# Hybrid layer: chunked state-space scan and gated causal attention, merged and projected

A Trainium2 kernel in Tile, and a series of changes to it. Each change is traced through the code, then its result is given.

The kernel normalises a 1024 by 1024 input, turns it into high and low F32R operands, and computes its input projections, except the one by `wdf`, as pairs of column blocks, each pair in seven block products. `Stream` holds these products as a list of steps and gives them out in halves, so that they run between the pieces of other generators: `dt_and_f`, the state-space scan `ssd`, its norm `gate_and_norm`, and the attention generators `scores` and `outputs`. Matmuls and transposes keep program order through `mm` and `turn`, while VectorE, ScalarE, GpSimd and the DMA queues are ordered by tracked reads and writes of tiles. Tiles rotate through the slots of their tag, and intermediate rows pass between phases through DRAM tensors such as `zg_dram`, `ys_dram` and `ms_dram`. From the last attention outputs on, both branches are multiplied by their output weights, gated, added and passed through the last projection.

## The inputs

The reference program's inputs, by name, type and shape:

~~~text
x: float32 [1, 1024, 1024]
pre_norm_g: float32 [1, 1024]
w_in: float32 [1, 1024, 9248]
conv_w: float32 [1, 4, 2048]
conv_b: float32 [1, 2048]
dt_bias: float32 [1, 16]
a_log: float32 [1, 16]
d_skip: float32 [1, 16]
ssm_norm_g: float32 [1, 1024]
fgate_b: float32 [1, 16]
w_branch_ssm: float32 [1, 1024, 1024]
w_branch_att: float32 [1, 1024, 1024]
w_out: float32 [1, 1024, 1024]
post_norm_g: float32 [1, 1024]
~~~

## The kernel

This version passes the check below. Parts that the changes do not touch are left out, as marked.

~~~python
import itertools
from contextlib import ExitStack
import concourse.bass as bass
from concourse import mybir
from concourse._compat import with_exitstack
from concourse.masks import make_identity
F32 = mybir.dt.float32
F32R = mybir.dt.float32r
BF16 = mybir.dt.bfloat16
AF = mybir.ActivationFunctionType
ALU = mybir.AluOpType
AX = mybir.AxisListType
PSUM = bass.MemoryType.PSUM
P = 128
T = 1024
D = 1024
NK = D // P
KH = NK // 2
NT = T // P
HALF = 512
NG = 4
HEADS = 16
EPS = 1e-6
NEG = -1.0e30
OFF_Z, OFF_X, OFF_DT = 0, 1024, 3072
OFF_B, OFF_C = 2048, 2560
OFF_Q, OFF_K, OFF_V, OFF_F = 3088, 4112, 5136, 6160
OFF_ZA, OFF_GS, OFF_GA = 6176, 7200, 8224
# ... lines 29 to 42 left out
_COLS = _unit_columns()
_UNIT = {key: i for i, key in enumerate(_COLS)}
# ... lines 45 to 58 left out
def _chain(*gens):
    for g in gens:
        yield from g
def _run(gen):
    for _ in gen:
        pass
def half(ch):
    return slice(ch * HALF, (ch + 1) * HALF)
@with_exitstack
def hybrid_layer(ctx: ExitStack, tc, a, out):
    nc = tc.nc
    const = ctx.enter_context(tc.tile_pool(name="const", bufs=1))
    gp = ctx.enter_context(tc.tile_pool(name="gp", bufs=4))
    ident = const.tile([P, P], F32, name="ident")
    make_identity(nc, ident)
    onesr = const.tile([P, P], F32R, name="onesr")
    ones = onesr.bitcast(F32)
    nc.vector.memset(ones, 1.0)
    tri = const.tile([P, P], F32, name="tri")
    nc.gpsimd.affine_select(tri, ones, [[1, P]], ALU.is_ge, 0.0, base=0, channel_multiplier=-1)
    stri = const.tile([P, P], F32, name="stri")
    nc.gpsimd.affine_select(stri, ones, [[-1, P]], ALU.is_gt, 0.0, base=0, channel_multiplier=1)
    cst = const.tile([P, 128], F32, name="cst")
    nc.scalar.dma_start(cst, a["cst"])
    cw = cst[:, 0:64].rearrange("p (i j) -> p i j", j=4)
    cb = cst[:, 64:80]
    preg = cst[:, 80:88]
    ng = cst[:, 88:96]
    dsk = cst[:, 96:104]
    alog = cst[:, 104:120]
    bdf = cst[0:32, 120:121]
    epst = const.tile([P, 1], F32, name="epst")
    nc.vector.memset(epst, EPS)
    warm = const.tile([P, 1], F32, name="warm")
    nc.scalar.activation(warm, epst, AF.Sqrt)
    eps4 = const.tile([P, 1], F32, name="eps4")
    nc.vector.memset(eps4, 4.0 * EPS)
    nc.vector.tensor_scalar(cst[:, 0:80], cst[:, 0:80], 0.5, None, ALU.mult)
    f_dram = tc.dram_tile([HEADS, T], F32, name="f_dram")
    st_dram = tc.dram_tile([NK, 4, T], F32, name="st_dram")
# ... lines 99 to 112 left out
    ms_dram = tc.dram_tile([NK, P, T], F32, name="ms_dram")
    def mm(*args, **kw):
        return tc.keep_in_program_order(nc.tensor.matmul(*args, **kw))
    def turn(out_, in_, idn=ident):
        return tc.keep_in_program_order(nc.tensor.transpose(out_, in_, idn))
    def small(name="th"):
        return gp.tile([P, HALF], F32, tag="th", name=name)
    nfcol = const.tile([P, NT, HEADS], F32, name="nfcol")
    phase_a = ExitStack()
    wp = phase_a.enter_context(tc.tile_pool(name="wp", bufs=1))
    pj = phase_a.enter_context(tc.tile_pool(name="pj", bufs=1, space=PSUM))
    second = ExitStack()
    pjx = second.enter_context(tc.tile_pool(name="pjx", bufs=1, space=PSUM, side="right"))
    xp = phase_a.enter_context(tc.tile_pool(name="xp", bufs=1))
    XOPS = ("b11", "b21", "-b22", "t1", "-t2", "t3", "t4")
    xop = {
        n: tuple(xp.tile([P, KH, HALF], F32R, name=f"x{i}{part}") for part in "hl") for i, n in enumerate(XOPS)
    }
    def column_halves(key):
        if key[0] == "v":
            quad, j = divmod(key[1], 2)
            return [a["wv"][quad, h][:, :, j * P : (j + 1) * P] for h in range(2)]
        u = a["wu"][_UNIT[key]]
        return [u[:, 0:KH, :], u[:, KH:NK, :]]
    class Pair:
        def __init__(self, keys, handlers):
            self.keys, self.handlers = keys, handlers
            self.raw, self.op, self.s = {}, {}, {}
        def load(self, names):
            for n in names:
                t = wp.tile([P, KH, P], F32, tag="raw", bufs=6, name="raw")
                nc.sync.dma_start(t, column_halves(self.keys[int(n[1]) - 1])[int(n[2]) - 1])
                self.raw[n] = t
        def split(self, which, src):
            op = wp.tile([P, 2, KH, P], F32R, tag="wop", bufs=4, name="wop")
# ... lines 148 to 150 left out
        def total(self, x, y):
            t = wp.tile([P, KH, P], F32, tag="sum", bufs=2, name="sum")
            nc.vector.tensor_tensor(t, x, y, ALU.add)
            return t
        def prepare(self, which):
# ... lines 156 to 171 left out
            elif which == 3:
                self.split(3, self.s2)
        def matmuls(self, ps, which, x, first):
            op = self.op.pop(which)
            xh, xl = xop[x]
# ... lines 177 to 184 left out
        def keep(self, ps):
            s = wp.tile([P, HALF], F32, tag="s", bufs=3, name="s")
            with tc.high_priority():
                nc.scalar.activation(s, ps, AF.Copy)
            return s
        def give(self, unit, ch, ps, s=None, how=None):
            dst, post = self.handlers[unit]
            d = dst(ch)
# ... lines 193 to 202 left out
        def do(self, which):
            if which == 1:
                self.b = self.bank.tile([P, HALF], F32, tag="b", bufs=1, name="pb")
                yield from self.matmuls(self.b, 1, "b11", True)
                self.k1 = self.keep(self.b)
            elif which == 2:
                ps = pj.tile([P, HALF], F32, tag="d", bufs=1, name="pd")
# ... lines 210 to 214 left out
            elif which == 5:
                self.c = pj.tile([P, HALF], F32, tag="c", bufs=1, name="pc")
# ... lines 217 to 226 left out
    class Stream:
        def __init__(self, pairs, double):
            self.pairs = pairs
            for n, p in enumerate(pairs):
                p.bank = pjx if n < double and n % 2 else pj
            p, q, r = pairs[0:3]
            self.steps = [(p, 1), (p, 2), (q, 1), (q, 2)] + [(p, n) for n in (6, 5, 7, 4, 3)]
            self.steps += [(q, 6), (q, 5), (q, 7), (r, 1), (q, 4), (q, 3)]
            for n in range(2, len(pairs)):
                p, nxt = pairs[n], pairs[n + 1] if n + 1 < len(pairs) else None
                early = [(nxt, 1)] if n + 1 < double else []
                late = [(nxt, 1)] if n + 1 >= double and nxt is not None else []
                self.steps += [(p, 2), (p, 6), (p, 5), (p, 7)] + early + [(p, 4), (p, 3)] + late
            self.double = pairs[double:]
            self.at = 0
# ... lines 242 to 250 left out
        def prepare(self, p, which):
# ... lines 252 to 255 left out
            if which == 4 and i + 2 < len(self.pairs):
                self.pairs[i + 2].load(("a11", "a12"))
        def after(self, halves, fn):
            self.waiting.append([halves, fn])
        def half(self):
            if self.run is None:
                if self.at == len(self.steps):
                    return False
                if self.at + 3 < len(self.steps):
                    self.prepare(*self.steps[self.at + 3])
                p, which = self.steps[self.at]
                self.run = p.do(which)
                next(self.run)
            else:
                for _ in self.run:
                    pass
                self.run = None
                self.at += 1
            for w in self.waiting:
                w[0] -= 1
            for w in [w for w in self.waiting if w[0] <= 0]:
                self.waiting.remove(w)
                w[1]()
            return True
        def halves(self, n):
            for _ in range(n):
                self.half()
                if self.run is None and self.at and self.at < len(self.steps):
                    p, which = self.steps[self.at - 1]
                    if which == 7 and p in self.double:
                        return
        def until(self, pair):
            last = max(n for n, (p, _) in enumerate(self.steps) if p is pair)
            while self.at <= last:
                self.half()
        def beside(self, gen):
            for n in gen:
                self.halves(n)
    def tanh_gate(dram, i):
        t = {}
        def dst(ch):
            t[ch] = small()
            return t[ch]
        def post(ch):
            nc.scalar.activation(t[ch], t[ch], AF.Tanh, scale=0.5)
            nc.sync.dma_start(dram[i, :, half(ch)], t[ch])
        return dst, post
    def silu_gate(dram, i):
        t = {}
        def dst(ch):
            t[ch] = small()
            return t[ch]
        def post(ch):
            th = small()
            nc.scalar.activation(th, t[ch], AF.Tanh, scale=0.5)
            nc.vector.scalar_tensor_tensor(th, th, 1.0, t[ch], ALU.add, ALU.mult)
            nc.sync.dma_start(dram[i, :, half(ch)], th)
        return dst, post
    def parts(hdram, ldram, i, scale):
        t = {}
        def dst(ch):
            t[ch] = small()
            return t[ch]
# ... lines 319 to 326 left out
    def dt_and_f():
        def rows(tag, bufs):
            t = sp.tile([P, 4, P], F32, tag=tag, bufs=bufs, name="rows")
            return t.rearrange("p a b -> p (a b)")[0:HEADS, :]
        pair = [
            sp.tile([P, 4, P], F32, tag="csb", bufs=2, name="t").rearrange("p a b -> p (a b)") for _ in range(2)
# ... lines 333 to 336 left out
        ea = sp.tile([P, HEADS], F32, name="ea")
        nc.scalar.activation(ea, alog, AF.Exp)
        pt = pp.tile([P, HALF], F32, tag="tr", bufs=2, name="pt_df")
        for c in range(NT):
            turn(
                pt[:, c * 32 : (c + 1) * 32], dft[c // 4][0:32, (c % 4) * P : (c % 4 + 1) * P], ident[0:32, 0:32]
            )
        nc.vector.tensor_copy(u, pt[:, 0 : NT * 32].rearrange("p (c h) -> p c h", c=NT))
        yield 2
        nc.vector.scalar_tensor_tensor(w, u, -1.0, u, ALU.mult, ALU.max)
        nc.scalar.activation(w, w, AF.Exp, scale=-1.0)
        nc.vector.tensor_scalar(zz, w, 2.0, None, ALU.add)
        nc.vector.reciprocal(zz, zz)
        nc.vector.tensor_tensor(zz, zz, w, ALU.mult)
        nc.vector.tensor_tensor(z2, zz, zz, ALU.mult)
        yield 2
        nc.vector.tensor_scalar(w, z2, 1.0 / 17.0, 1.0 / 15.0, ALU.mult, ALU.add)
        for n in (13, 11, 9, 7, 5, 3, 1):
            nc.vector.tensor_tensor(w, w, z2, ALU.mult)
            nc.vector.tensor_scalar(w, w, 1.0 / n, None, ALU.add)
        nc.vector.tensor_tensor(w, w, zz, ALU.mult)
        yield 4
        nc.vector.tensor_scalar(z2[:, :, 0:16], u[:, :, 0:16], 0.0, None, ALU.max)
        nc.vector.tensor_scalar(z2[:, :, 16:32], u[:, :, 16:32], 0.0, None, ALU.min)
        nc.vector.scalar_tensor_tensor(
            dtn[:, :, 0:16], w[:, :, 0:16], 2.0, z2[:, :, 0:16], ALU.mult, ALU.add
        )
        nc.vector.scalar_tensor_tensor(
            dtn[:, :, 16:32], w[:, :, 16:32], -2.0, z2[:, :, 16:32], ALU.mult, ALU.add
        )
        nc.vector.scalar_tensor_tensor(
# ... lines 368 to 371 left out
        pe_ = pp.tile([P, HALF], F32, tag="tr", bufs=2, name="pt_te")
# ... lines 373 to 378 left out
        for ch in range(2):
            csr = rows("m4", 2)
            pc = pp.tile([P, HALF], F32, tag="tr", bufs=2, name="pt_cs")
# ... lines 382 to 387 left out
        for ch in range(2):
            pf = pp.tile([P, HALF], F32, tag="tr", bufs=2, name="pt_f")
# ... lines 390 to 404 left out
        pt = pp.tile([P, HALF], F32, tag="tr", bufs=2, name="pt_nf")
# ... lines 406 to 411 left out
    def conv(g, name, tile_idx):
        st = {"have": set()}
        def dst(ch):
            if "u" not in st:
                st["u"] = sp.tile([P, T + 4], F32, tag="u", bufs=2, name="u")
                nc.vector.memset(st["u"][:, 0:3], 0.0)
            return st["u"][:, 3 + ch * HALF : 3 + (ch + 1) * HALF]
        def chunk(ch):
            if name not in groups[g]:
                tag = name[0:2] if name[0] == "x" else name
                groups[g][name] = sp.tile([P, T], F32, tag=tag, bufs=2 if name[0] == "x" else 1, name=name)
# ... lines 423 to 442 left out
    def values(i):
# ... lines 444 to 447 left out
        def turned_values(ch):
            tr = pp.tile([P, HALF], F32, tag="tr", bufs=2, name="tr_v")
# ... lines 450 to 454 left out
        def post(ch):
            stream.after(2, lambda: turned_values(ch))
        return dst, post
    def ssd(g):
# ... lines 459 to 461 left out
        def first(c):
            cs = slice(c * P, (c + 1) * P)
            s = at[c]
            csb = s["csb"] = sp.tile([P, 4, P], F32, tag="csb", bufs=2, name="csb")
            nc.sync.dma_start(csb, cs_dram[hs, cs].unsqueeze(0).to_broadcast([P, 4, P]))
            tr = pp.tile([P, HALF], F32, tag="tr", bufs=2, name="tr")
            turn(tr[:, 0:P], xs[0][:, cs])
            turn(tr[:, P : 2 * P], xs[1][:, cs])
            if c < NT - 1:
                turn(tr[:, 2 * P : 3 * P], bt[:, cs])
            mm(tr[:, 3 * P :], bt[:, cs], ct[:, cs], start=True, stop=True)
            xdt = s["xdt"] = sp.tile([P, 4, 64], F32, tag="xdt", bufs=2, name="xdt")
            nc.vector.tensor_tensor(
                xdt, tr[:, 0 : 2 * P].rearrange("p (h d) -> p h d", h=4),
                dtn[:, c, hs].unsqueeze(2).to_broadcast([P, 4, 64]), ALU.mult,
            )
            cbm = sp.tile([P, P], F32, tag="cbm", bufs=2, name="cbm")
            nc.vector.tensor_tensor(cbm, tr[:, 3 * P :], tri, ALU.mult)
            if c < NT - 1:
                bn = s["bn"] = sp.tile([P, P], F32, tag="bn", bufs=2, name="bn")
                nc.scalar.activation(bn, tr[:, 2 * P : 3 * P], AF.Copy)
            m4 = s["m4"] = sp.tile([P, 4, P], F32, tag="m4", bufs=2, name="m4")
            for h in range(4):
                nc.scalar.activation(
                    m4[:, h, :], csb[:, h, :], AF.Relu, scale=-1.0, bias=cscol[:, c, 4 * g + h : 4 * g + h + 1]
                )
            nc.scalar.activation(m4, m4, AF.Exp, scale=-1.0)
            nc.vector.tensor_tensor(m4, m4, cbm.unsqueeze(1).to_broadcast([P, 4, P]), ALU.mult)
        def more(c):
            cs = slice(c * P, (c + 1) * P)
            s = at[c]
            if c > 0:
                ce = s["ce"] = sp.tile([P, 4, P], F32, tag="ce", bufs=1, name="ce")
                nc.scalar.activation(ce, s["csb"], AF.Exp)
                nc.gpsimd.tensor_tensor(ce, ce, ct[:, cs].unsqueeze(1).to_broadcast([P, 4, P]), ALU.mult)
            if c < NT - 1:
                xe = s["xe"] = sp.tile([P, 4, 64], F32, tag="xe", bufs=1, name="xe")
                nc.gpsimd.tensor_tensor(
                    xe, s["xdt"], tend[:, c, hs].unsqueeze(2).to_broadcast([P, 4, 64]), ALU.mult
                )
        def second(c, prev, yps):
            s = at[c]
            new = None
            if c < NT - 1:
                st = pp.tile([P, 4, 64], F32, tag="st", bufs=1, name="st")
                mm(st, s["bn"], s["xe"], start=True, stop=True)
                new = sp.tile([P, 4, 64], F32, tag="prev", bufs=3, name="new")
# ... lines 509 to 531 left out
            return new
        prev = yps = None
        first(0)
        more(0)
        yield 2
        for c in range(NT):
            if c + 1 < NT:
                first(c + 1)
            yield 2
            if c % 2 == 0:
                yps = pp.tile([P, 2, 2 * P], F32, tag="y", bufs=1, name="yps")
            prev = second(c, prev, yps)
            if c + 1 < NT:
                more(c + 1)
            yield 2
    def gate_and_norm(g):
        xs = [groups[g][f"xs{j}"] for j in range(2)]
        for ch in range(2):
            sl = half(ch)
            sq = []
            for j in range(2):
                z = small()
                nc.sync.dma_start(z, zg_dram[2 * g + j, :, sl])
                nc.vector.tensor_tensor(xs[j][:, sl], xs[j][:, sl], z, ALU.mult)
                nc.scalar.activation(z, xs[j][:, sl], AF.Square)
                sq.append(z)
            nc.vector.tensor_tensor(sq[0], sq[0], sq[1], ALU.add)
            sqp = [sp.tile([P, 4, P], F32, tag="m4", bufs=2, name="sqp") for _ in range(2)]
            sqp = [t.rearrange("p a b -> p (a b)").bitcast(F32R) for t in sqp]
            nc.scalar.activation(sqp[0], sq[0], AF.Copy)
            nc.vector.tensor_tensor(sqp[1], sq[0], sqp[0], ALU.subtract)
            yield 6
            pv = pp.tile([P, HALF], F32, tag="tr", bufs=2, name="pv")
            for j in range(2):
                mm(pv, onesr, sqp[j], start=(j == 0), stop=(j == 1))
            row = sp.tile([P, 4, P], F32, tag="ce", bufs=1, name="row").rearrange("p a b -> p (a b)")[0:1, :]
            nc.scalar.activation(row, pv[0:1, :], AF.Identity, bias=eps4[0:1, :], scale=1.0 / 256.0)
            nc.sync.dma_start(r_dram[g : g + 1, sl], row)
        rc = sp.tile([P, NT], F32, tag="rc", bufs=1, name="rc")
        nc.sync.dma_start(rc, r_dram[g].rearrange("(b p) -> p b", p=P))
        yield 4
        nc.scalar.activation(rc, rc, AF.Sqrt)
        nc.vector.reciprocal(rc, rc)
        nc.sync.dma_start(rr_dram[g].rearrange("(b p) -> p b", p=P), rc)
        yield 4
        for ch in range(2):
            sl = half(ch)
            r = small()
            nc.sync.dma_start(r, rr_dram[g : g + 1, sl].to_broadcast([P, HALF]))
            for j in range(2):
                i = 2 * g + j
                nc.vector.scalar_tensor_tensor(
                    xs[j][:, sl], xs[j][:, sl], ng[:, i : i + 1], r, ALU.mult, ALU.mult
                )
                nc.sync.dma_start(ys_dram[i, :, sl], xs[j][:, sl])
            yield 1
    def both(kind, i, handler):
        return Pair(((kind, 2 * i), (kind, 2 * i + 1)), (handler(2 * i), handler(2 * i + 1)))
    def groups_pairs(g):
        return [
            Pair((("b", g), ("c", g)), (conv(g, "bt", 8 + g), conv(g, "ct", 12 + g))),
            both("z", g, lambda i: silu_gate(zg_dram, i)),
            Pair((("x", 2 * g), ("x", 2 * g + 1)), tuple(conv(g, f"xs{j}", 2 * g + j) for j in range(2))),
            both("q", g, lambda i: parts(qh_dram, ql_dram, i, -0.125)),
            both("k", g, lambda i: parts(kh_dram, kl_dram, i, 1.0)),
            both("v", g, values),
        ]
    by_group = [groups_pairs(g) for g in range(NG)]
    order = [p for ps in by_group for p in ps]
    order[0:4] = [order[n] for n in (1, 3, 0, 2)]
    order.insert(6, both("gs", 0, lambda i: tanh_gate(gs_dram, i)))
    late = [both("za", g, lambda i: silu_gate(za_dram, i)) for g in range(4)]
    late += [both("gs", g, lambda i: tanh_gate(gs_dram, i)) for g in range(1, 4)]
    late += [both("ga", g, lambda i: tanh_gate(ga_dram, i)) for g in range(4)]
    with tc.tile_pool(name="pro", bufs=1, reuse_waits="tile", side="right") as pro, tc.tile_pool(
        name="prop", bufs=1, space=PSUM, reuse_waits="tile", side="right"
    ) as prop:
        wdf = pro.tile([P, NK, 32], F32, name="wdf")
        nc.scalar.dma_start(wdf, a["wdf"])
        npreg = pro.tile([P, NK], F32, name="npreg")
        nc.vector.tensor_scalar(npreg, preg, -1.0, None, ALU.mult)
        ss = pro.tile([P, NT], F32, name="ss")
        rstd = pro.tile([P, NT], F32, name="rstd")
        low = pro.tile([P, NK, HALF], F32, name="low")
        df = [prop.tile([32, HALF], F32, name=f"df{n}") for n in range(2)]
        def load_tiles(hf):
            tiles = []
            for t in range(4 * hf, 4 * hf + 4):
                xt = pro.tile([P, D], F32, tag="xt", bufs=6, name="xt")
                nc.sync.dma_start(xt, a["x"][t * P : (t + 1) * P, :])
                tiles.append(xt)
            return tiles
        def norm_tiles(hf, tiles):
            for t, xt in enumerate(tiles, 4 * hf):
                sqt = wp.tile([P, HALF], F32, tag="s", bufs=3, name="sqt").bitcast(BF16)
                nc.scalar.activation(sqt, xt, AF.Square, accum_out=ss[:, t : t + 1])
                nc.scalar.activation(rstd[:, t : t + 1], ss[:, t : t + 1], AF.Sqrt, bias=epst, scale=1.0 / D)
                nc.vector.reciprocal(rstd[:, t : t + 1], rstd[:, t : t + 1])
                nc.vector.tensor_scalar(xt, xt, rstd[:, t : t + 1], None, ALU.mult)
        def turned(tiles, k):
            pt = prop.tile([P, HALF], F32, tag="pt", bufs=2, name="pt")
            for j in range(4):
                turn(pt[:, j * P : (j + 1) * P], tiles[j][:, k * P : (k + 1) * P])
            return pt
        def put(name, j, src, sign=1.0):
            h, l = (p[:, j, :] for p in xop[name])
            nc.scalar.activation(h, src, AF.Copy, scale=sign)
            if sign == 1.0:
                nc.vector.tensor_tensor(l, src, h, ALU.subtract)
            else:
                nc.vector.scalar_tensor_tensor(l, src, sign, h, ALU.mult, ALU.subtract)
        tiles = load_tiles(0)
        stream = Stream(order + late, len(order))
        norm_tiles(0, tiles)
        tiles2 = load_tiles(1)
        stream.begin()
        for k in range(NK):
            pt = turned(tiles, k)
            nc.vector.tensor_scalar(low[:, k, :], pt, preg[:, k : k + 1], None, ALU.mult)
            put("b11" if k < KH else "b21", k % KH, low[:, k, :])
        norm_tiles(1, tiles2)
        for j in range(KH):
            up = []
            for k in (j, j + KH):
                pt = turned(tiles2, k)
                up.append(pro.tile([P, HALF], F32, tag="up", bufs=2, name="up"))
                nc.scalar.activation(up[-1], pt, AF.Copy, scale=preg[:, k : k + 1])
            stream.halves(1)
            b11, b21 = low[:, j, :], low[:, j + KH, :]
            for k, m in ((j, b11), (j + KH, b21)):
                mm(df[0], wdf[:, k, :], m, start=(j == 0 and k == j), stop=(j == KH - 1 and k != j))
            t1 = small()
            nc.vector.tensor_tensor(t1, up[0], b11, ALU.subtract)
            put("t1", j, t1)
            t2 = small()
            nc.vector.tensor_tensor(t2, up[1], t1, ALU.subtract)
            put("-t2", j, t2, -1.0)
            stream.halves(1)
            for k, m in ((j, up[0]), (j + KH, up[1])):
                mm(df[1], wdf[:, k, :], m, start=(j == 0 and k == j), stop=(j == KH - 1 and k != j))
            nc.vector.tensor_tensor(b11, t2, b11, ALU.subtract)
            nc.vector.tensor_tensor(b21, t2, b21, ALU.subtract)
        stream.halves(2)
        for j in range(KH):
            put("t3", j, low[:, j, :])
        stream.halves(1)
        for j in range(KH):
            put("t4", j, low[:, j + KH, :])
        stream.halves(1)
        for j in range(KH):
            pt = turned(tiles2, j + KH)
            h, l = (p[:, j, :] for p in xop["-b22"])
            g = npreg[:, j + KH : j + KH + 1]
            nc.scalar.activation(h, pt, AF.Copy, scale=g)
            nc.vector.scalar_tensor_tensor(l, pt, g, h, ALU.mult, ALU.subtract)
        dft = [small("dft") for n in range(2)]
        for n in range(2):
            nc.scalar.activation(dft[n][0:32, :], df[n], AF.Identity, bias=bdf)
        stream.halves(2)
    with tc.tile_pool(name="ssm", bufs=1, reuse_waits="tile", side="right") as sp, tc.tile_pool(
        name="ssmp", bufs=1, space=PSUM, reuse_waits="tile", side="right"
    ) as pp:
        dtn = sp.tile([P, NT, 32], F32, name="dtn")
        da = sp.tile([P, NT, HEADS], F32, name="da")
        tend = sp.tile([P, NT, HEADS], F32, name="tend")
        cdec = sp.tile([P, NT, HEADS], F32, name="cdec")
        cscol = sp.tile([P, NT, HEADS], F32, name="cscol")
        norm = dt_and_f()
        for g in range(NG):
            stream.beside(norm)
            stream.until(by_group[g][2])
            stream.halves(7)
            stream.beside(ssd(g))
            stream.until(order[6] if g == 0 else by_group[g][5])
            norm = gate_and_norm(g)
        stream.beside(norm)
    second.close()
    with tc.tile_pool(name="att", bufs=1, reuse_waits="tile", side="right") as ap, tc.tile_pool(
        name="attp", bufs=1, space=PSUM, reuse_waits="tile", side="right"
    ) as pp:
        rows = [slice(64 * e, 64 * e + 64) for e in range(2)]
        nones = ap.tile([P, P], F32R, name="nones")
        nc.vector.memset(nones.bitcast(F32), -1.0)
        nmr = []
        for h in range(2):
            nmr.append(ap.tile([P, HALF], F32R, name=f"nmr{h}"))
            nc.vector.memset(nmr[h].bitcast(F32), 0.0)
        def load(hp, h):
            o = {}
            for n, dram in (("kh", kh_dram), ("qh", qh_dram), ("kl", kl_dram), ("ql", ql_dram)):
                o[n] = ap.tile([P, HALF], F32R, tag=f"{n}{h}", name=n)
                nc.sync.dma_start(o[n].bitcast(F32), dram[hp, :, half(h)])
            return o
        def load_f(hp):
            fb = ap.tile([P, 2, T], F32, tag="fb", name="fb")
            nc.sync.dma_start(fb, f_dram[2 * hp : 2 * hp + 2, :].unsqueeze(0).to_broadcast([P, 2, T]))
            return fb
        def to_rows(cols, n, dst, after):
            tp = pp.tile([P, HALF], F32, tag="s", bufs=4, name="tp")
            turn(tp[0:n, 0:P], cols)
            st = ap.tile([16, P], F32, tag="st", bufs=2, name="st")
# ... lines 733 to 736 left out
        def flush():
            for fn in waiting:
                fn()
            waiting.clear()
        def scores(hp, qk, fb, av_of):
            nm = [ap.tile([P, 2, NT], F32, tag=f"nm{h}", bufs=2, name="nm") for h in range(2)]
            sm = [ap.tile([P, 2, NT], F32, tag=f"sm{h}", bufs=2, name="sm") for h in range(2)]
            nr = [ap.tile([P, 2, 4], F32R, tag=f"nr{h}", bufs=2, name="nr") for h in range(2)]
            dd = ap.tile([P, 2, 2, NT], F32, tag="dd", bufs=2, name="dd")
            def unit(i, h):
                c0, c1 = h * HALF, min((h + 1) * HALF, (i + 1) * P)
                w = c1 - c0
                isl = slice(i % 4 * P, i % 4 * P + P)
                q, k = qk[i // 4], qk[h]
                if h == i // 4:
                    gsl = slice(i * P, (i + 1) * P)
                    nc.gpsimd.affine_select(
                        fb[:, :, gsl], fb[:, :, gsl], [[0, 2], [-1, P]], ALU.is_ge, -NEG, base=0, channel_multiplier=1
                    )
                s = [pp.tile([P, HALF], F32, tag="s", bufs=4, name="s") for e in range(2)]
                for m, (x, y) in enumerate((("qh", "kh"), ("qh", "kl"), ("ql", "kh"))):
                    for e in range(2):
                        mm(s[e][:, 0:w], q[x][rows[e], isl], k[y][rows[e], 0:w], start=(m == 0), stop=(m == 2))
                sf = ap.tile([P, 2, HALF], F32, tag="p", bufs=3, name="sf")
                for e in range(2):
                    nc.vector.tensor_tensor_reduce(
                        sf[:, e, 0:w], s[e][:, 0:w], fb[:, e, c0:c1], 1.0, 3.0e38, ALU.add, ALU.min,
                        nm[h][:, e, i : i + 1],
                    )
                for e in range(2):
                    nc.scalar.activation(
                        sf[:, e, 0:w], sf[:, e, 0:w], AF.Exp, scale=-1.0, bias=nm[h][:, e, i : i + 1],
                        accum_out=sm[h][:, e, i : i + 1],
                    )
            def settle(r):
                sl = slice(4 * r, 4 * r + 4)
                hs = range(r + 1)
                if r == 1:
                    nc.vector.tensor_tensor(nr[1], nm[0][:, :, sl], nm[1][:, :, sl], ALU.min)
                else:
                    nc.vector.tensor_copy(nr[0], nm[0][:, :, sl])
                for h in hs:
                    nc.vector.tensor_tensor(dd[:, h, :, sl], nr[r].bitcast(F32), nm[h][:, :, sl], ALU.subtract)
                    nc.scalar.activation(dd[:, h, :, sl], dd[:, h, :, sl], AF.Exp)
                    nc.vector.tensor_tensor(sm[h][:, :, sl], sm[h][:, :, sl], dd[:, h, :, sl], ALU.mult)
                if r == 1:
                    nc.vector.tensor_tensor(sm[0][:, :, sl], sm[0][:, :, sl], sm[1][:, :, sl], ALU.add)
            def send(r):
                def there():
                    for e in range(2):
                        nc.sync.dma_start(nmr[r][64 * e : 64 * e + 1, :].bitcast(F32), st_dram[hp, e : e + 1, half(r)])
                to_rows(
                    nr[r].bitcast(F32).rearrange("p e i -> p (e i)"), 8,
                    st_dram[hp, 0:2, half(r)].rearrange("e (i p) -> e i p", p=P), there,
                )
            def sums():
                nc.vector.tensor_scalar(sm[0], sm[0], 2.0, None, ALU.mult)
                nc.vector.reciprocal(sm[0], sm[0])
            def send_sums():
                to_rows(
                    sm[0].rearrange("p e i -> p (e i)"), 16,
                    st_dram[hp, 2:4, :].rearrange("e (i p) -> e i p", p=P), lambda: None,
                )
            unit(7, 1)
            unit(6, 1)
            yield 1
            flush()
            unit(5, 1)
            unit(4, 1)
            yield 1
            unit(7, 0)
            unit(6, 0)
            yield 2
# ... lines 810 to 813 left out
            unit(3, 0)
            unit(2, 0)
            send(1)
            yield 1
            unit(1, 0)
            unit(0, 0)
            settle(0)
            sums()
            waiting.append(lambda: send(0))
            yield 1
            flush()
            waiting.append(send_sums)
        def outputs(hp, qk, v, more):
            for h in (1, 0):
                last = 4 * h + 3
                av = []
                def unit(b, h=h, last=last, q=qk[h], av=av):
                    k = qk[b // 4]
                    bsl = slice(b % 4 * P, b % 4 * P + P)
                    o = max(b * P - h * HALF, 0)
                    w = HALF - o
                    s = [pp.tile([P, HALF], F32, tag="s", bufs=4, name="sT") for e in range(2)]
                    for m, (x, y) in enumerate((("kh", "qh"), ("kl", "qh"), ("kh", "ql"))):
                        for e in range(2):
                            mm(s[e][:, 0:w], k[x][rows[e], bsl], q[y][rows[e], o:], start=(m == 0), stop=False)
                    for e in range(2):
                        mm(s[e][:, 0:w], nones[rows[e], :], nmr[h][rows[e], o:], start=False, stop=True)
                    pt = ap.tile([P, 2, HALF], F32, tag="p", bufs=3, name="pt")
                    for e in range(2):
                        nc.scalar.activation(
                            pt[:, e, 0:w], s[e][:, 0:w], AF.Exp, scale=-1.0,
                            bias=nfcol[:, b, 2 * hp + e : 2 * hp + e + 1],
                        )
                    if b >= 4 * h:
                        nc.gpsimd.affine_select(
                            pt[:, :, 0:P], pt[:, :, 0:P], [[0, 2], [1, P]], ALU.is_ge, 0.0, base=0,
                            channel_multiplier=-1,
                        )
                    def weigh():
                        if not av:
                            av.append(pp.tile([P, HALF], F32, tag="av", bufs=1, name="av"))
                        for e in range(2):
                            mm(
                                av[0][rows[e], o:], v[:, b, rows[e]], pt[:, e, 0:w],
                                start=(b == 0), stop=(b == last), skip_group_check=True,
                            )
                    return weigh
                def done(h=h, av=av):
                    sl = half(h)
                    z = small()
                    nc.sync.dma_start(z, za_dram[hp, :, sl])
                    rb = small()
                    for e in range(2):
                        nc.sync.dma_start(rb[rows[e], :], st_dram[hp, 2 + e : 3 + e, sl].to_broadcast([64, HALF]))
                    nc.gpsimd.tensor_tensor(z, z, rb, ALU.mult)
                    nc.vector.tensor_tensor(z, av[0], z, ALU.mult)
                    nc.sync.dma_start(ya_dram[hp, :, sl], z)
                for b in range(0, last + 1, 2):
                    flush()
                    waiting.append(unit(b))
                    waiting.append(unit(b + 1))
                    if b + 2 > last:
                        waiting.append(done)
                        more(h)
                    yield 1 if b < 4 * h else 2
        def load_v(hp):
            v = ap.tile([P, NT, P], F32, tag="v", name="v")
            nc.sync.dma_start(v, v_dram[hp])
            return v
        qk = {(0, h): load(0, h) for h in (1, 0)}
        fb = load_f(0)
        stream.halves(8)
        for hp in range(NK):
            for n, room in enumerate(scores(hp, [qk[hp, 0], qk[hp, 1]], fb, None)):
# ... lines 888 to 890 left out
            if hp + 1 < NK:
                fb = load_f(hp + 1)
            def more(h):
                if hp + 1 < NK:
                    qk[hp + 1, h] = load(hp + 1, h)
            if hp + 1 < NK:
                stream.beside(outputs(hp, [qk[hp, 0], qk[hp, 1]], v, more))
        while stream.half():
            pass
        phase_a.close()
        wq = ctx.enter_context(tc.tile_pool(name="wq", bufs=2))
        pms = ExitStack()
        pmm = pms.enter_context(tc.tile_pool(name="pmm", bufs=3, space=PSUM))
        def load_split(src, shape):
            raw = wq.tile(shape, F32, tag="raw", name="raw")
            nc.sync.dma_start(raw, src)
            wh = wq.tile(shape, F32R, tag="wh", bufs=3, name="wh")
            nc.scalar.activation(wh, raw, AF.Copy)
            wl = wq.tile(shape, F32R, tag="wl", bufs=3, name="wl")
            nc.vector.tensor_tensor(wl, raw, wh, ALU.subtract)
            return wh, wl
        def product(src, xh, xl, evac, chs=(0, 1)):
            wh, wl = load_split(src, [P, NK, P])
            for ch in chs:
                sl = half(ch)
                ps = pmm.tile([P, HALF], F32, tag="mm", name="ps_in")
                for k in range(NK):
                    mm(ps, wh[:, k, :], xh[k][:, sl], start=(k == 0), stop=False)
                    mm(ps, wh[:, k, :], xl[k][:, sl], start=False, stop=False)
                    mm(ps, wl[:, k, :], xh[k][:, sl], start=False, stop=(k == NK - 1))
                evac(ch, sl, ps)
                yield 5.2
        def split_rows(pool, dram, name):
            yh = [pool.tile([P, T], F32R, name=f"{name}h{i}") for i in range(NK)]
            yl = [pool.tile([P, T], F32R, name=f"{name}l{i}") for i in range(NK)]
            def go():
                for i in range(NK):
                    raw = wq.tile([P, T], F32, tag="raw", name="raw_y")
                    nc.sync.dma_start(raw, dram[i])
                    nc.scalar.activation(yh[i], raw, AF.Copy)
                    nc.vector.tensor_tensor(yl[i], raw, yh[i], ALU.subtract)
                    yield 1.2
            return yh, yl, go()
        brs = ExitStack()
        bs = brs.enter_context(tc.tile_pool(name="brs", bufs=1, reuse_waits="tile"))
        ysh, ysl, go = split_rows(bs, ys_dram, "ys")
        def ssm_evac(i):
            def evac(ch, sl, ps):
                g = small()
                nc.sync.dma_start(g, gs_dram[i, :, sl])
                nc.vector.scalar_tensor_tensor(g, g, 1.0, ps, ALU.add, ALU.mult)
                nc.sync.dma_start(ms_dram[i, :, sl], g)
            return evac
        def ssm_product(i, chs=(0, 1)):
            return product(a["wbs"][i], ysh, ysl, ssm_evac(i), chs)
        def first_products():
            ws = [load_split(a["wbs"][i], [P, NK, P]) for i in range(2)]
            chunks = ((0, 0), (0, 1), (1, 0))
            ps = [pmm.tile([P, HALF], F32, tag="mm", name="ps_in") for _ in chunks]
            for k in range(NK):
                for n, (i, ch) in enumerate(chunks):
                    wh, wl = ws[i]
                    for m, (w, y) in enumerate(((wh, ysh), (wh, ysl), (wl, ysh))):
                        mm(
                            ps[n], w[:, k, :], y[k][:, half(ch)], start=(k == 0 and m == 0),
                            stop=(k == NK - 1 and m == 2),
                        )
                yield
            for n, (i, ch) in enumerate(chunks):
                ssm_evac(i)(ch, half(ch), ps[n])
        products = first_products()
        for n, _ in enumerate(outputs(hp, [qk[hp, 0], qk[hp, 1]], v, more)):
            for _ in range((3, 1, 1, 1, 1, 1)[n]):
                next(go, None)
            if n:
                next(products)
        next(products, None)
        flush()
        for _ in products:
            pass
        _run(ssm_product(1, (1,)))
    for i in range(2, 6):
        _run(ssm_product(i))
    with tc.tile_pool(name="brb", bufs=1, reuse_waits="tile", side="right") as bp:
        yh, yl, go = split_rows(bp, ya_dram, "ya")
        _interleave(_chain(*(ssm_product(i) for i in (6, 7))), 21.0, go, 10.0)
        brs.close()
        big = ctx.enter_context(tc.tile_pool(name="big", bufs=1, reuse_waits="tile"))
        mh = big.tile([P, NK, T], F32R, name="mh")
        ml = big.tile([P, NK, T], F32R, name="ml")
        for i in range(NK):
            def evac(ch, sl, ps, i=i):
                msr = small("msr")
                nc.sync.dma_start(msr, ms_dram[i, :, sl])
                m = small("m")
                nc.sync.dma_start(m, ga_dram[i, :, sl])
                nc.vector.scalar_tensor_tensor(m, m, 1.0, ps, ALU.add, ALU.mult)
                nc.vector.tensor_tensor(m, m, msr, ALU.add)
                nc.scalar.activation(mh[:, i, sl], m, AF.Copy)
                nc.vector.tensor_tensor(ml[:, i, sl], m, mh[:, i, sl], ALU.subtract)
            _run(product(a["wba"][i], yh, yl, evac))
    pms.close()
    with tc.tile_pool(name="fin", bufs=1, reuse_waits="tile", side="right") as fp, tc.tile_pool(
        name="finp", bufs=6, space=PSUM, reuse_waits="tile", side="right"
    ) as pp:
        wo = [load_split(a["wo"][k * P : (k + 1) * P, :], [P, D]) for k in range(3)]
        woh = fp.tile([P, NK - 3, D], F32R, name="woh")
        wol = fp.tile([P, NK - 3, D], F32R, name="wol")
        for k in range(3, NK):
            raw = wq.tile([P, D], F32, tag="raw", name="raw")
# ... lines 1001 to 1004 left out
        postg = fp.tile([P, D], F32, name="postg")
        nc.gpsimd.dma_start(postg, a["postg"])
        def out_mm(po, t, k, chs=(0, 1)):
            tsl = slice(t * P, (t + 1) * P)
            wh, wl = wo[k]
# ... lines 1010 to 1014 left out
        def finish(po, t):
            tsl = slice(t * P, (t + 1) * P)
            xr = fp.tile([P, D], F32, tag="xr", bufs=2, name="xr")
            nc.gpsimd.dma_start(xr, a["x"][tsl, :])
            ot = fp.tile([P, D], F32, tag="ot", bufs=3, name="ot")
            sq = fp.tile([P, HALF], F32, tag="sq", bufs=2, name="sq")
            ssq = fp.tile([P, 2], F32, tag="ssq", bufs=2, name="ssq")
# ... lines 1022 to 1033 left out
        def out_tiles():
            return [pp.tile([P, HALF], F32, tag="po", name="po") for _ in range(2)]
# ... lines 1036 to 1073 left out
def kernel(**inputs):
# ... lines 1075 to 1079 left out
    aps = {
        k: nc.dram_tensor(f"in_{k}", v.shape, mybir.dt.from_np(v.dtype), kind="ExternalInput").ap()
        for k, v in arrays.items()
    }
    o = nc.dram_tensor("out_0_dram", (T, D), F32, kind="ExternalOutput").ap()
# ... lines 1085 to 1089 left out
~~~

## The check

Each version is built for the chip and then run in the instruction-level simulator with its race detector on. The run must end, and the outputs must be finite and agree with the reference within bounds. A version can fail by a data race (a PSUM bank conflict among them), a semaphore race, a deadlock, NaN or inf, wrong values, a read of memory that it has not written, or a refusal by the build. The simulator fills memory that was never written with NaN and refuses most reads of bytes that still belong to an earlier tile. Tile gives a tile its slot at its first write; tiles of one tag take their slots in the order in which the code first writes them, while other ready work may be reordered; a deadlock over slots is found when the kernel is built.

## Change 1, to the kernel above

~~~diff
--- before.py
+++ after.py
@@ -702,7 +702,7 @@
             stream.until(by_group[g][2])
             stream.halves(7)
             stream.beside(ssd(g))
-            stream.until(order[6] if g == 0 else by_group[g][5])
+            stream.until(by_group[g][5])
             norm = gate_and_norm(g)
         stream.beside(norm)
     second.close()
@@ -799,11 +799,11 @@
                 )
             unit(7, 1)
             unit(6, 1)
-            yield 1
+            yield 2
             flush()
             unit(5, 1)
             unit(4, 1)
-            yield 1
+            yield 2
             unit(7, 0)
             unit(6, 0)
             yield 2
@@ -814,13 +814,13 @@
             unit(3, 0)
             unit(2, 0)
             send(1)
-            yield 1
+            yield 2
             unit(1, 0)
             unit(0, 0)
             settle(0)
             sums()
             waiting.append(lambda: send(0))
-            yield 1
+            yield 2
             flush()
             waiting.append(send_sums)
         def outputs(hp, qk, v, more):
@@ -875,7 +875,7 @@
                     if b + 2 > last:
                         waiting.append(done)
                         more(h)
-                    yield 1 if b < 4 * h else 2
+                    yield 2
         def load_v(hp):
             v = ap.tile([P, NT, P], F32, tag="v", name="v")
             nc.sync.dma_start(v, v_dram[hp])
~~~

The change makes group 0 wait on `by_group[0][5]` instead of `order[6]` and raises several attention yields from 1 to 2. Two things are to be checked: whether `gate_and_norm(0)` and the steps left of the `gs` pair can share the four `th` slots without a cycle, and whether `Stream.halves` does nothing harmful in attention once `self.steps` is exhausted.

`halves(7)` and the 34 halves of `ssd(0)` carry the stream at least 41 halves past the x pair. At two halves a step that is 7 steps for k, 7 for v, and 6.5 of the 7 that end with step 3 of `gs`. So `until(by_group[0][5])` runs nothing, and at most one half of `gs` now falls behind the first `z` tiles of `gate_and_norm(0)`. A `z` tile waits for its `zg_dram` load and for `xs`, and is freed by VectorE and ScalarE work that no `gs` matmul feeds. A `gs` tile is freed by `AF.Tanh` and a store. The four `th` slots keep turning and no circle closes.

`half` returns False at `self.at == len(self.steps)` before it touches `prepare` or `waiting`, and `halves` indexes `self.steps` only under `self.at < len(self.steps)`. Exhausted calls change nothing. A yield of 2 runs at least one half even with the early return after step 7, so `za_dram` stores move only earlier relative to `done`. `while stream.half()` takes what is left before `phase_a.close()`.

Verdict: it passes the check.

Result: the version passed the check.

## Change 2, to the kernel above

~~~diff
--- before.py
+++ after.py
@@ -566,22 +566,23 @@
                 mm(pv, onesr, sqp[j], start=(j == 0), stop=(j == 1))
             row = sp.tile([P, 4, P], F32, tag="ce", bufs=1, name="row").rearrange("p a b -> p (a b)")[0:1, :]
             nc.scalar.activation(row, pv[0:1, :], AF.Identity, bias=eps4[0:1, :], scale=1.0 / 256.0)
-            nc.sync.dma_start(r_dram[g : g + 1, sl], row)
+            nc.gpsimd.dma_start(r_dram[g : g + 1, sl], row)
         rc = sp.tile([P, NT], F32, tag="rc", bufs=1, name="rc")
-        nc.sync.dma_start(rc, r_dram[g].rearrange("(b p) -> p b", p=P))
-        yield 4
+        nc.gpsimd.dma_start(rc, r_dram[g].rearrange("(b p) -> p b", p=P))
+        yield 5
         nc.scalar.activation(rc, rc, AF.Sqrt)
         nc.vector.reciprocal(rc, rc)
-        nc.sync.dma_start(rr_dram[g].rearrange("(b p) -> p b", p=P), rc)
-        yield 4
+        nc.gpsimd.dma_start(rr_dram[g].rearrange("(b p) -> p b", p=P), rc)
+        r = [sp.tile([P, 4, P], F32, tag="csb", bufs=2, name="r").rearrange("p a b -> p (a b)") for _ in range(2)]
+        for ch in range(2):
+            nc.gpsimd.dma_start(r[ch], rr_dram[g : g + 1, half(ch)].to_broadcast([P, HALF]))
+        yield 5
         for ch in range(2):
             sl = half(ch)
-            r = small()
-            nc.sync.dma_start(r, rr_dram[g : g + 1, sl].to_broadcast([P, HALF]))
             for j in range(2):
                 i = 2 * g + j
                 nc.vector.scalar_tensor_tensor(
-                    xs[j][:, sl], xs[j][:, sl], ng[:, i : i + 1], r, ALU.mult, ALU.mult
+                    xs[j][:, sl], xs[j][:, sl], ng[:, i : i + 1], r[ch], ALU.mult, ALU.mult
                 )
                 nc.sync.dma_start(ys_dram[i, :, sl], xs[j][:, sl])
             yield 1
~~~

The change issues the `r_dram` and `rr_dram` transfers of `gate_and_norm` from `nc.gpsimd`, loads both `r` tiles earlier under tag `csb`, and lengthens two yields. Two things are to be checked: whether the `rr_dram` store lands before the broadcast loads read it, and whether both `csb` slots are free for `r` and stay held until the last `scalar_tensor_tensor` reads them.

The store from `rc` writes row `g` of `rr_dram`, and both loads read `rr_dram[g : g + 1, half(ch)]`, inside that row. The Trainium skill's page "DMA: Bandwidth & Descriptors" says that a shared queue does not order a DMA behind an earlier one's data; the completion semaphore does. The read-after-write on the same DRAM row is tracked, so each load waits for the store's full count, whichever engine issues it. The copies are plain F32, which the GpSimd queue may carry.

Tag `csb` has two slots. Their last holders in `ssd(g)` are chunks 6 and 7, read by the Relu in `first` and the Exp in `more`, all emitted before `gate_and_norm(g)` begins and none waiting for `r`. `r[0]` and `r[1]` take one slot each, and a slot is released only after all accessors, here two `scalar_tensor_tensor` per tile. `stream.beside(norm)` exhausts the generator before `first(0)` of the next group asks for `csb`. That request waits for these reads, and they need only `r`, `ng` and `xs`.

Verdict: it passes the check.

Result: the version passed the check.

## Change 3, on top of change 1

~~~diff
--- before.py
+++ after.py
@@ -702,7 +702,7 @@
             stream.until(by_group[g][2])
             stream.halves(7)
             stream.beside(ssd(g))
-            stream.until(by_group[g][5])
+            stream.until(order[6] if g == 0 else by_group[g][5])
             norm = gate_and_norm(g)
         stream.beside(norm)
     second.close()
@@ -899,8 +899,7 @@
             pass
         phase_a.close()
         wq = ctx.enter_context(tc.tile_pool(name="wq", bufs=2))
-        pms = ExitStack()
-        pmm = pms.enter_context(tc.tile_pool(name="pmm", bufs=3, space=PSUM))
+        pmm = ctx.enter_context(tc.tile_pool(name="pmm", bufs=2, space=PSUM))
         def load_split(src, shape):
             raw = wq.tile(shape, F32, tag="raw", name="raw")
             nc.sync.dma_start(raw, src)
@@ -909,9 +908,9 @@
             wl = wq.tile(shape, F32R, tag="wl", bufs=3, name="wl")
             nc.vector.tensor_tensor(wl, raw, wh, ALU.subtract)
             return wh, wl
-        def product(src, xh, xl, evac, chs=(0, 1)):
+        def product(src, xh, xl, evac):
             wh, wl = load_split(src, [P, NK, P])
-            for ch in chs:
+            for ch in range(2):
                 sl = half(ch)
                 ps = pmm.tile([P, HALF], F32, tag="mm", name="ps_in")
                 for k in range(NK):
@@ -934,42 +933,20 @@
         brs = ExitStack()
         bs = brs.enter_context(tc.tile_pool(name="brs", bufs=1, reuse_waits="tile"))
         ysh, ysl, go = split_rows(bs, ys_dram, "ys")
-        def ssm_evac(i):
+        def ssm_product(i):
             def evac(ch, sl, ps):
                 g = small()
                 nc.sync.dma_start(g, gs_dram[i, :, sl])
                 nc.vector.scalar_tensor_tensor(g, g, 1.0, ps, ALU.add, ALU.mult)
                 nc.sync.dma_start(ms_dram[i, :, sl], g)
-            return evac
-        def ssm_product(i, chs=(0, 1)):
-            return product(a["wbs"][i], ysh, ysl, ssm_evac(i), chs)
-        def first_products():
-            ws = [load_split(a["wbs"][i], [P, NK, P]) for i in range(2)]
-            chunks = ((0, 0), (0, 1), (1, 0))
-            ps = [pmm.tile([P, HALF], F32, tag="mm", name="ps_in") for _ in chunks]
-            for k in range(NK):
-                for n, (i, ch) in enumerate(chunks):
-                    wh, wl = ws[i]
-                    for m, (w, y) in enumerate(((wh, ysh), (wh, ysl), (wl, ysh))):
-                        mm(
-                            ps[n], w[:, k, :], y[k][:, half(ch)], start=(k == 0 and m == 0),
-                            stop=(k == NK - 1 and m == 2),
-                        )
-                yield
-            for n, (i, ch) in enumerate(chunks):
-                ssm_evac(i)(ch, half(ch), ps[n])
-        products = first_products()
-        for n, _ in enumerate(outputs(hp, [qk[hp, 0], qk[hp, 1]], v, more)):
-            for _ in range((3, 1, 1, 1, 1, 1)[n]):
+            return product(a["wbs"][i], ysh, ysl, evac)
+        for _ in outputs(hp, [qk[hp, 0], qk[hp, 1]], v, more):
+            for _ in range(2):
                 next(go, None)
-            if n:
-                next(products)
-        next(products, None)
         flush()
-        for _ in products:
-            pass
-        _run(ssm_product(1, (1,)))
-    for i in range(2, 6):
+        _run(go)
+        _run(ssm_product(0))
+    for i in range(1, 6):
         _run(ssm_product(i))
     with tc.tile_pool(name="brb", bufs=1, reuse_waits="tile", side="right") as bp:
         yh, yl, go = split_rows(bp, ya_dram, "ya")
@@ -989,7 +966,6 @@
                 nc.scalar.activation(mh[:, i, sl], m, AF.Copy)
                 nc.vector.tensor_tensor(ml[:, i, sl], m, mh[:, i, sl], ALU.subtract)
             _run(product(a["wba"][i], yh, yl, evac))
-    pms.close()
     with tc.tile_pool(name="fin", bufs=1, reuse_waits="tile", side="right") as fp, tc.tile_pool(
         name="finp", bufs=6, space=PSUM, reuse_waits="tile", side="right"
     ) as pp:
~~~

The change restores the `order[6]` wait, replaces `first_products` by plain `ssm_product` calls, and keeps `pmm` open to the end with two buffers. Two things are to be checked: whether `pmm` and the six-buffer `finp` pool fit in PSUM together, and whether all `ysh` and `ysl` rows are written before `ssm_product(0)` reads them and each `ms_dram` row is still produced once.

A `[P, HALF]` F32 tile takes 512 × 4 bytes, one 2 KiB bank of eight. `pmm` has two slots for `mm`, and `finp` six for `po`, which makes 2 + 6 = 8 banks. Inside attention, `phase_a.close()` has already returned the banks of `pj`, so tag `s` with four, `av` with one and `mm` with two make 7. The attention pool leaves with its `with` before `finp` opens. Both sets fit.

`outputs` yields six times, four for `h = 1` and two for `h = 0`, and each yield calls `next(go, None)` twice. That is 12 calls for 8 rows, and `_run(go)` drains the generator in any case. Every `yh[i]` and `yl[i]` is therefore written in the code before `_run(ssm_product(0))`, and the matmuls wait for those tracked writes.

`ssm_product` is called for 0, then for `range(1, 6)`, then for 6 and 7: eight rows, each once, with both halves from `for ch in range(2)`. The loads into `msr` come after all of them, and `order[6]` is the inserted `gs` pair.

Verdict: it passes the check.

Result: the version passed the check.

## Change 4, on top of change 2

~~~diff
--- before.py
+++ after.py
@@ -628,7 +628,10 @@
                 nc.scalar.activation(sqt, xt, AF.Square, accum_out=ss[:, t : t + 1])
                 nc.scalar.activation(rstd[:, t : t + 1], ss[:, t : t + 1], AF.Sqrt, bias=epst, scale=1.0 / D)
                 nc.vector.reciprocal(rstd[:, t : t + 1], rstd[:, t : t + 1])
-                nc.vector.tensor_scalar(xt, xt, rstd[:, t : t + 1], None, ALU.mult)
+                if hf == 0:
+                    nc.vector.tensor_scalar(xt, xt, rstd[:, t : t + 1], None, ALU.mult)
+                else:
+                    nc.gpsimd.tensor_scalar(xt, xt, rstd[:, t : t + 1], None, ALU.mult)
         def turned(tiles, k):
             pt = prop.tile([P, HALF], F32, tag="pt", bufs=2, name="pt")
             for j in range(4):
~~~

The change scales the second half's `xt` tiles with `nc.gpsimd.tensor_scalar` and leaves the first half on `nc.vector`. Two things are to be checked: whether the build accepts this instruction on GpSimd with the per-partition scalar `rstd[:, t : t + 1]`, and whether it is ordered after `nc.vector.reciprocal` writes `rstd` and before `turned` reads the `tiles2` tiles.

`xt` and `rstd` are F32 tiles of `pro`, a pool without `space=`, so both lie in SBUF. The Trainium skill's page "GPSIMD Engine Reference" excludes PSUM operands, and treats an elementwise multiply on this engine as a question of speed. The scalar `rstd[:, t : t + 1]` is one value per partition. Core k reads and writes only partitions 16k to 16k+15 of `xt`, in place, and reads its own rows of `rstd`, so no core depends on another core's output. Nothing on that page refuses the instruction.

For `t` from 4 to 7, ScalarE squares `xt` and takes the root, and VectorE's `nc.vector.reciprocal` writes column `t`. The GpSimd read of that column is a tracked read-after-write across engines, so it waits for the reciprocal's completion. Its write of `xt` waits likewise for the Square that reads the tile. `turned(tiles2, k)` is called only after `norm_tiles(1, tiles2)`, and its transposes read the same tiles, so TensorE waits for the GpSimd write.

Verdict: it passes the check.

Result: the version passed the check.
